# A change to a kernel

A Trainium2 kernel in raw Bass. Each change is traced through the code before it is run; then its result is given, and at the end why.

## The inputs

From the reference program:

~~~python
D_MODEL = 1024
BATCH = 1
SEQ = 512
DEPTH = 2
DEC_BATCH = 8
DEC_SEQ = 16
PAST_LEN = 1024
CHUNK = 64
A_HEADS = 16
A_HEAD_DIM = 64
A_WIDTH = A_HEADS * A_HEAD_DIM
A_DECAY_RANK = 64
A_ICLR_RANK = 64
A_GATE_RANK = 128
A_COLS = 3 * A_WIDTH + A_DECAY_RANK + A_ICLR_RANK + A_GATE_RANK
A_GN_EPS = 64e-5
B_HEADS = 4
B_KEY_DIM = 256
B_VAL_DIM = 512
B_QK_WIDTH = B_HEADS * B_KEY_DIM
B_V_WIDTH = B_HEADS * B_VAL_DIM
B_COLS = 2 * B_QK_WIDTH + 2 * B_V_WIDTH
GATE_COLS = 2 * D_MODEL
IN_COLS = A_COLS + B_COLS + GATE_COLS
FFN_HIDDEN = 4 * D_MODEL
ROPE_BASE = 10000.0
NORM_EPS = 1e-6
kernel_name = 'hybrid_rwkv7_retention_streaming_encoder_step'
_drawn_inputs = setup_inputs
def setup_inputs(seed: int = 0) -> dict:
    key = jax.random.key(seed)
    ks = jax.random.split(key, 32)
    f32 = jnp.float32
    def nrm(i, shape, scale):
        return jax.random.normal(ks[i], shape, f32) * scale
    return {
        'x_prompt': nrm(0, (BATCH, SEQ, D_MODEL), 1.0),
        'x_sample': nrm(1, (DEC_BATCH, DEC_SEQ, D_MODEL), 1.0),
        'state_shift': nrm(2, (DEPTH, DEC_BATCH, A_COLS), 1.0),
        'state_rwkv': nrm(3, (DEPTH, DEC_BATCH, A_HEADS, A_HEAD_DIM, A_HEAD_DIM), 0.3),
        'state_ret': nrm(4, (DEPTH, DEC_BATCH, B_HEADS, B_KEY_DIM, B_VAL_DIM), 0.3),
        'c_prompt': nrm(5, (BATCH, D_MODEL), 1.0),
        'c_sample': nrm(6, (DEC_BATCH, D_MODEL), 1.0),
        'ada_w': nrm(7, (DEPTH, D_MODEL, 6 * D_MODEL), 0.5 * D_MODEL ** -0.5),
        'ada_b': nrm(8, (DEPTH, 6 * D_MODEL), 0.02),
        'norm_pre': 1.0 + nrm(9, (DEPTH, 2, D_MODEL), 0.02),
        'norm_post': 1.0 + nrm(10, (DEPTH, 2, D_MODEL), 0.02),
        'w_in': nrm(11, (DEPTH, D_MODEL, IN_COLS), D_MODEL ** -0.5),
        'a_mu': jax.random.uniform(ks[12], (DEPTH, A_COLS), f32, 0.0, 1.0),
        'a_w0': jax.random.uniform(ks[13], (DEPTH, A_WIDTH), f32, -6.0, -1.0),
        'a_w2': nrm(14, (DEPTH, A_DECAY_RANK, A_WIDTH), 0.1),
        'a_a0': nrm(15, (DEPTH, A_WIDTH), 0.1),
        'a_a2': nrm(16, (DEPTH, A_ICLR_RANK, A_WIDTH), 0.5 * A_ICLR_RANK ** -0.5),
        'a_g2': nrm(17, (DEPTH, A_GATE_RANK, A_WIDTH), A_GATE_RANK ** -0.5),
        'a_kk': 0.85 + nrm(18, (DEPTH, A_WIDTH), 0.05),
        'a_ka': 1.0 + nrm(19, (DEPTH, A_WIDTH), 0.05),
        'a_rk': nrm(20, (DEPTH, A_HEADS, A_HEAD_DIM), 0.1),
        'a_ln_w': 1.0 + nrm(21, (DEPTH, A_WIDTH), 0.02),
        'a_ln_b': nrm(22, (DEPTH, A_WIDTH), 0.02),
        'w_branch_a': nrm(23, (DEPTH, A_WIDTH, D_MODEL), A_WIDTH ** -0.5),
        'w_branch_b': nrm(24, (DEPTH, B_V_WIDTH, D_MODEL), B_V_WIDTH ** -0.5),
        'w_out': nrm(25, (DEPTH, D_MODEL, D_MODEL), D_MODEL ** -0.5),
        'w_ffn_up': nrm(26, (DEPTH, D_MODEL, FFN_HIDDEN), D_MODEL ** -0.5),
        'w_ffn_down': nrm(27, (DEPTH, FFN_HIDDEN, D_MODEL), FFN_HIDDEN ** -0.5),
    }
def setup_inputs(seed=0):
    import zlib
    import numpy as np
    out = dict(_drawn_inputs(seed))
    spreads = {}
    factors = {'norm_post': 4.794, 'a_ln_w': 8.0, 'a_ln_b': 8.0}
    for name, (base, spread) in spreads.items():
        noise = np.random.default_rng([zlib.crc32(name.encode()), seed]).standard_normal(out[name].shape)
        drawn = base * np.exp(spread * noise) if base else spread * noise
        out[name] = __import__('jax').numpy.asarray(drawn.astype(out[name].dtype))
    for name, factor in factors.items():
        out[name] = (out[name] * factor).astype(out[name].dtype)
    return out
~~~

## The kernel

This version passes the check below. Parts that the changes do not touch are left out, as marked.

~~~python
import numpy as np
import concourse.bass as bass
from concourse import mybir
from contextlib import ExitStack
F32 = mybir.dt.float32
F32R = mybir.dt.float32r
ACT = mybir.ActivationFunctionType
ALU = mybir.AluOpType
D = 1024
DEPTH = 2
SEQ, DEC_B, DEC_T, PAST = 512, 8, 16, 1024
TOK = SEQ + DEC_B * DEC_T
HALF = TOK // 2
NBLK = TOK // 128
PB = SEQ // 128
KD = D // 128
# ... lines 17 to 26 left out
SCR = 20508
C_ID, C_BD, C_ONE = 0, 128, 256
# ... lines 29 to 81 left out
        g = 1.0 - 2.0 ** (-5.0 - h)
        d = np.arange(SEQ)[None, :] - i[:, None]
        k[:, K_MW + SEQ * h:K_MW + SEQ * (h + 1)] = np.where(d >= 0, g ** np.maximum(d, 0), 0) * scale
        d = i[None, :] - i[:, None]
        k[:, K_MS + 128 * h:K_MS + 128 * (h + 1)] = np.where((d >= 0) & same, g ** np.maximum(d, 0), 0) * scale
        k[:, K_QD + DEC_T * h:K_QD + DEC_T * (h + 1)] = g ** (np.arange(DEC_T) + 1.0)
        for b in range(PB):
            k[:, K_KP + PB * h + b] = g ** (SEQ - 1.0 - (128 * b + i)) * scale
        for e in range(2):
            k[:, K_KS + 2 * h + e] = np.where(i // DEC_T % 2 == e, g ** (DEC_T - 1.0 - i % DEC_T), 0) * scale
    return c, k
Z_ALL = 12 * RH
GATE0 = Z_ALL + 8
SPILLED = Z_ALL + 16
STORED = SPILLED - 2
FILLS = ["fa"] + [f"f{p}" for p in range(PAIRS)] + ["fz"]
OWN_TILES = dict(zip(FILLS, [3, 6] + [7] * (PAIRS - 2) + [10, 3]))
POINTS = {"in": 2, "v": 1, "s": 1, "y": 1, "x": 1, "t": 1, "z": 1, "lt": 0, "la": 2, "lb": 2, "lb6": 1, "uw": 1, "ca": 1, "cb": 1, "cb3": 3, "pre": 1, "pre1": 2, "pre2": 2, "post": 2, "end": 99}
def filler(l, name):
    g = number_jobs()[0][l, name]
    first = sum(OWN_TILES[n] for n in FILLS[:FILLS.index(name)])
    out = [("own", first + i) for i in range(OWN_TILES[name])]
    if name[1].isdigit() and int(name[1]) < PAIRS - 1:
        out[1:1] = [("rkv", i) for i in range(3)]
    return [(g + i, *o) for i, o in enumerate(out)]
def jobs_of_layer():
    jobs = [("lora", 2, 8, "a"), ("rkv0", 3, 8, "a")]
    jobs += [(n, OWN_TILES[n] + 3 * (n[1].isdigit() and int(n[1]) < PAIRS - 1), 8, "a") for n in FILLS]
    jobs.append(("ba", 8, 8, "v"))
    for h in range(RH):
        jobs.append((f"bb{h}", 8, 4, "v"))
    jobs.append(("out", 8, 8, "v"))
    for f in range(8):
        jobs.append((f"up{f}", 4, 8, "a"))
        jobs.append((f"down{f}", 8, 4, "v"))
    return jobs
def number_jobs():
    start, freed_by, kt = {}, [], []
    for l in range(DEPTH):
        for name, n, k, by in jobs_of_layer():
            start[l, name] = len(freed_by)
            freed_by += [by] * n
            kt += [k] * n
    return start, freed_by, kt
def rw_groups(lv):
    return (0, 1, 2) if lv < S_LEVELS else (0, 1)
def group_blocks(g):
    return range(4 * g, min(4 * g + 4, 2 * NBLK))
TURNS = (("v", 4), ("v", 0), ("v", 1), ("v", 2), ("v", 3), ("k", 4, 0), ("k", 1, 2), ("k", 3))
STEPS = [(b, k) for b in (0, 1, 4, 5) for k in range(2)]
LEVEL_GROUPS = [f"{lv}.{g}" for lv in range(1, LEVELS) for g in rw_groups(lv)]
STAGES = {
    "pe_tr": [f"{w}{b}" for b in range(NBLK) for w in "ts"],
    "pe_in": ["z", "lt0", "lt1", "lt2"] + [f"{w}{lv}.{g}" for lv in range(1, LEVELS) for w in "TX" for g in rw_groups(lv)] + ["uw"],
    "pe_gn": ["gn1", "rows", "over", "gate"],
    "pe_pr": ["wi0", "wi1", "ss", "kb", "bs"],
    "pe_ch": ["new0", "sT", "u1", "new1", "su", "u2", "us", "new2", "u3", "new3", "y", "snew", "spo", "sout"],
    "ve_tr": [n for b in range(NBLK) for n in [f"s{2 * b}", f"s{2 * b + 1}"] + [f"e{b // 2}"] * (b % 2 or b == PB)],
    "ve_in": ["x0.0", "x0.1", "x0.2"] + [f"T{n}" for n in LEVEL_GROUPS],
    "ve_gn": ["yc", "var", "gr", "gm", "ya"],
    "ve_pr": ["sk", "kr", "rk", "kb", "bo", "ea", "ab"],
    "ve_ch": ["u0", "ss1", "u1", "ss2", "u2", "u4", "ss3", "um", "u3", "ss4", "snew"],
    "ac_tr": [f"t{b}" for b in range(NBLK)],
    "ac_in": ["z"] + [f"X{n}" for n in LEVEL_GROUPS] + ["uw"],
    "ac_gn": ["sq", "sd"],
    "ac_pr": ["sig0", "sig1", "sq", "nr", "ea", "exp"],
    "ac_ch": ["sT", "su", "y", "spo", "sout"],
    "pe_rt": [f"a{i}" for i in range(8)] + ["st0", "s0", "s1", "st1", "s2", "s3", "st2", "s4", "y0", "st3", "y1", "st4", "y2", "x0", "y3",
                                           "st5", "x1", "st6", "x2", "st7", "ys", "x3", "sp0", "rs", "sp1", "xs"],
    "ve_rt": ["ks", "st0", "p0", "p1", "st1", "p2", "p3", "st2", "p4", "st3", "r0", "r1", "st4", "r2", "m0", "r3", "st5", "m1", "lo0",
              "st6", "m2", "lo1", "st7", "m3", "lo2", "r4", "lo3", "m4", "lo4"],
    "ac_rt": [f"a{i}" for i in range(8)] + ["sd0", "sd1", "e0", "sd2", "e1", "sd3", "e2", "e3", "hi0", "hi1", "hi2", "sq4", "sd4", "e4", "sp0",
                                            "hi3", "sp1", "hi4"],
    "ve_ro": ["rope"],
}
ADA_N = 256
ADA_LAYER = 6 * D // ADA_N
ADA_FIRST = 2 * D // ADA_N
ADA_OUT = (0, 0, 2, 2, 2, 2, 2, 2)
ADA_POST, ADA_PRE = 4, 1
# ... lines 162 to 167 stand in the diff
    return [f"{name}.{i}" for i in range(8)]
def pre_marks(tag):
    out = []
    for j in range(5):
        out += [f"hx{tag}.{j}"] * (j < 4) + [f"h{tag}.{j - 1}"] * (j > 0)
    return out
def count_marks(head, tail):
    out = []
    for l in range(DEPTH):
        out += [(l, n) for n in head(l)]
        out += [(l, n) for n in tail(l)]
    assert len(set(out)) == len(out)
    return {k: n + 1 for n, k in enumerate(out)}
def marks_pe():
    return count_marks(lambda l: (["par", "ct"] + [f"x{b}" for b in range(NBLK)]) * (l == 0) + ["n0", "n0b"],
                       lambda l: ["mix", "mixb", "nsh", "n1", "n1b"] + ["next"] * (l < DEPTH - 1) + ["ffn", "ffnb"] + four("o") * (l == DEPTH - 1))
def marks_ve():
    return count_marks(lambda l: ["q0", "var0", "rs0"] + pre_marks("0") + ["lora"],
                       lambda l: ["mg0", "mg1", "ms0", "mg2", "ms1", "mg3", "ms2", "ms3", "qm", "varm", "rsm"] + four("xm") + ["x1", "q1", "var1", "rs1"] + pre_marks("1") + ["mod2"] * (l == 0) + ["qf", "varf", "rsf"] + four("xf") + ["x2"])
def marks_ac():
    return count_marks(lambda l: (["silu", "par", "ct"] + [f"x{b}" for b in range(NBLK)] + four("sq0") + ["sd0", "mod"] if l == 0 else four("sq0") + ["sd0"]) + four("hi0") + ["lora"],
                       lambda l: ["mh0", "mh1", "mh2", "mh3"] + eight("sqm") + ["mod1"] * (l == 0) + ["sdm", "nsh"] + four("sq1") + ["sd1"] + four("hi1") + ["mod2"] * (l == 0) + ["next"] * (l < DEPTH - 1) + eight("sqf") + ["sdf"] + ["modn"] * (l < DEPTH - 1) + four("o") * (l == DEPTH - 1))
def build(nc, io, outs, scratch):
    START, FREED_BY, KT = number_jobs()
    TILES = len(FREED_BY)
    PEV, VEV, ACV = marks_pe(), marks_ve(), marks_ac()
    def freed(g, by):
        return FREED_BY[:g].count(by)
    with ExitStack() as ctx:
        def sb(name, cols, dt=F32):
            return ctx.enter_context(nc.sbuf_tensor(name, [128, cols], dt))
        def sem(name):
            return ctx.enter_context(nc.semaphore(name))
        h_hi, h_lo = sb("h_hi", KD * TOK, F32R), sb("h_lo", KD * TOK, F32R)
        r_hi, r_lo = sb("r_hi", 4 * TOK, F32R), sb("r_lo", 4 * TOK, F32R)
        w_raw, w_hi, w_lo = sb("w_raw", 2 * D), sb("w_hi", 2 * D, F32R), sb("w_lo", 2 * D, F32R)
        c1 = sb("c1", NC1)
        par = sb("par", 162)
        mod = sb("mod", 48 * NSTREAM)
        mulp = sb("mulp", 4 * 8 * NSTREAM)
        nsh = sb("nsh", A_T * NSTREAM)
        psh = sb("psh", A_T * DEC_B)
        lw = sb("lw", 2 * D)
        acc = sb("acc", KD * TOK)
        ct = sb("ct", 8 * 32)
        scr = sb("scr", SCR)
        ps = ctx.enter_context(nc.psum_tensor("ps", [128, 8, 512], F32))
        def tiles(buf, n=TOK):
            return buf[:].rearrange("p (t n) -> p t n", n=n)
        H = (tiles(h_hi), tiles(h_lo))
        R = (tiles(r_hi), tiles(r_lo))
        WR, WH, WL = (b[:].rearrange("p (s k n) -> p s k n", s=2, n=128) for b in (w_raw, w_hi, w_lo))
        ACC = tiles(acc)
        ident, bones, ones = c1[:, C_ID:C_ID + 128], c1[:, C_BD:C_BD + 128], c1[:, C_ONE:C_ONE + 128]
        MOD = mod[:].rearrange("p (t s) -> p t s", s=NSTREAM)
        MUL = mulp[:].rearrange("p (w t s) -> p w t s", w=4, s=NSTREAM)
        NSH = nsh[:].rearrange("p (t s) -> p t s", s=NSTREAM)
        PSH = psh[:].rearrange("p (t s) -> p t s", s=DEC_B)
        P_ADA, P_PRE, P_POST, P_MU = 0, 48, 64, 80
        P_W0, P_A0, P_KK, P_KA, P_RK, P_LW, P_LB = (106 + 8 * i for i in range(7))
        def cut(at, cols, n=None):
            v = scr[:, at:at + cols]
            return (v.rearrange("p (t n) -> p t n", n=n) if n else v), at + cols
        X, at = cut(0, KD * TOK, TOK)
        S1, at = cut(at, KD * TOK, TOK)
        XR, at2 = cut(at, NBLK * D, D)
        TM, at3 = cut(at, 2 * TOK, TOK)
        FT, at3 = cut(at3, 2 * TOK, TOK)
        RS, at3 = cut(at3, TOK)
        RT = RS[:, 0:2 * NBLK].rearrange("p (b q) -> p b q", q=2)
        at4 = 2 * KD * TOK + 8192
        PR, at4 = cut(at4, 256)
        CR, at4 = cut(at4, D)
        SH2, at4 = cut(at4, 2 * 128, 128)
        CT = ct[:].rearrange("p (k n) -> p k n", n=32)
        AWS, at4 = cut(2 * KD * TOK + 3200, 2 * KD * ADA_N, KD * ADA_N)
        NSR, at4 = cut(at4, 7 * 128)
        TM0, _ = cut(2 * KD * TOK, KD * ADA_N)
        assert at4 <= 2 * KD * TOK + 8192
        ROW, _ = cut(SCR - 2 * ADA_N, 2 * ADA_N, ADA_N)
# ... lines 248 to 292 left out
        ZT, _ = cut(SCR - 2 * TOK, 2 * TOK, TOK)
# ... lines 294 to 312 left out
        H_MW, H_MS, H_QD, H_KP, H_KS = (C2[:, 2 * TOK + a:2 * TOK + a + n] for a, _, n in HEAD_CONSTS)
        cosT, sinT = C2[:, 0:TOK], C2[:, TOK:2 * TOK]
        MS, _ = cut(2 * KD * TOK, KD * TOK, TOK)
        G1, _ = cut(KD * TOK, KD * TOK, TOK)
# ... lines 317 to 319 left out
        ve_order, ac_order = sem("ve_order"), sem("ac_order")
# ... lines 321 to 330 left out
        ada_used, ada_row, ada_turned = sem("ada_used"), sem("ada_row"), sem("ada_turned")
# ... lines 332 to 348 left out
        def two_banks(b):
            return ps[:, b:b + 2, 0:HALF]
# ... lines 351 to 357 left out
        def weight_of(l, name, i):
            if name == "lora":
# ... lines 360 to 366 left out
            if name in FILLS:
                _, kind, i = filler(l, name)[i]
# ... lines 369 to 381 left out
        def job_tiles(eng, l, name, tile, peel=0):
            g0 = START[l, name]
            n = dict((j[0], j[1]) for j in jobs_of_layer())[name]
            if n < 8 or name in FILLS or name == "ba":
                for i in range(n):
                    tile(g0 + i, i, (g0 + i) % 2)
                return
            for i in range(peel):
                tile(g0 + i, i, (g0 + i) % 2)
            with eng.Fori(peel // 2, n // 2) as turn:
                for s in range(2):
                    tile(turn * 2 + (g0 + s), turn * 2 + s, (g0 + s) % 2)
# ... lines 394 to 396 left out
        def part_of(l, name, emit, each=1):
            tiles_, units = units_in(name)
            at_ = [0]
            def point(where):
                count = POINTS[where if where in POINTS else where.rstrip("0123456789")] * each
                for _ in range(min(count, tiles_ * units - at_[0])):
# ... lines 403 to 416 left out
        def _(sp):
# ... lines 418 to 442 left out
            for l in range(DEPTH):
                if l == 0:
                    for n in range(ADA_FIRST):
                        if n == 4:
                            load_tile(l, "lora")
# ... lines 448 to 451 left out
                for name, *_ in jobs_of_layer()[l == 0:]:
                    load_tile(l, name)
        @block.gpsimd
        def _(po):
# ... lines 456 to 547 left out
                            wait_stage(po, "ac_rt", n, "sp1")
                        po.dma_start(outs[4][l, 0, h, 128 * k:128 * k + 128], YT[:, 2 if k == 0 else 0]).then_inc(kp_out, 16)
                    if h < RH - 1:
                        state(h + 1, 2)
                        wait_stage(po, "ve_rt", n, "lo4")
                        gates(h + 1)
                wait_stage(po, "ve_rt", RH * l + RH - 1, "lo4")
                po.wait_ge(kp_out, 32 * RH * (l + 1))
                for i in range(3):
                    po.wait_ge(sr_out[i], 16 * ((32 * (l + 1) - i + 2) // 3))
                po.wait_ge(m_out, 16 * (l + 1))
                for t in range(KD):
                    if t >= 3:
                        po.wait_ge(psum_read_v, freed(START[l, f"bb{RH - 1}"] + t - 2, "v"))
                    po.dma_start(G1[:, t], scratch["z"][Z_ALL + t]).then_inc(m_in[t], 16)
                    po.dma_start(MS[:, t], scratch["m"][:, t]).then_inc(m_in[t], 16)
                wait_mark(po, "ve", l, "mg3")
                po.dma_start(X, scratch["x"]).then_inc(x_back, 16)
                if l == 0:
                    for m in range(ADA_FIRST, ADA_AHEAD + 2):
                        ada_load(m)
                if l == 0:
                    for m in range(ADA_AHEAD + 2, ADA_AHEAD + ADA_POST + 2):
                        ada_load(m)
                wait_mark(po, "ac", l, "nsh")
                for g in range(4):
                    n = min(7, A_T - 7 * g) * 128
                    po.dma_start(outs[2][l][:, 896 * g:896 * g + n], NSR[32 * g:32 * g + 1, 0:n]).then_inc(sh_out, 16)
                    po.dma_start(outs[5][l][:, 896 * g:896 * g + n], NSR[32 * g + 1:32 * g + NSTREAM, 0:n]).then_inc(sh_out, 16)
                if l == 0:
                    for m in range(ADA_AHEAD + ADA_POST + 2, 2 * ADA_LAYER):
                        ada_load(m)
            for j in range(4):
                wait_mark(po, "ac", DEPTH - 1, f"o.{j}")
                cols = slice(256 * j, 256 * j + 256)
                po.dma_start(outs[0][0].rearrange("(b p) n -> p b n", p=128)[:, :, cols], XR[:, 0:PB, cols]).then_inc(y_out, 16)
                po.dma_start(outs[1].rearrange("b t n -> (b t) n")[:, cols], XR[:, PB, cols]).then_inc(y_out, 16)
            po.wait_ge(y_out, 16 * 8)
            po.wait_ge(sh_out, 128 * DEPTH)
        @block.tensor
        def _(pe):
            mark_n = [0]
            def mark(ins, *key):
                mark_n[0] += 1
                assert PEV[key] == mark_n[0], (key, mark_n)
                ins.then_inc(pe_mark, 1)
            def mm(out, lhsT, rhs, start=True, stop=True):
                return pe.matmul(out, lhsT, rhs, start=start, stop=stop, skip_group_check=True)
            def tr(out, in_):
                n = in_.shape[0]
                return pe.transpose(out, in_, c1[0:n, C_ID:C_ID + n])
            def psum_clear(g):
                pe.wait_ge(psum_read_a, freed(g, "a"))
                if freed(g, "v"):
                    pe.wait_ge(psum_read_v, freed(g, "v"))
            def operand_of(name, k, part):
                in_r = k < 4 if name == "ba" else int(name[2:]) % 2 if name[:2] == "bb" else name[:2] == "do"
                return (R if in_r else H)[part][:, k]
            ada_n, to_turn = [0], []
            def ada_turn():
                m = to_turn.pop()
                pe.wait_ge(ada_row, m + 1)
                for j in range(2):
                    t = 2 * (m % ADA_LAYER) + j
                    last = mm(ps[:, turned_bank(m), NSTREAM * t:NSTREAM * t + NSTREAM], ROW[:, m % 2, 128 * j:128 * j + 128], c1[:, C_SEL:C_SEL + NSTREAM])
                last.then_inc(ada_turned, 1)
            def ada(count):
                for m in range(ada_n[0], ada_n[0] + count):
                    if m < ADA_FIRST:
                        pe.wait_ge(ada_first[m], 16)
                    else:
                        pe.wait_ge(ada_in[m % 2], 16 * ((m - ADA_FIRST) // 2 + 1))
                    if m >= 2:
                        pe.wait_ge(ada_row, m - 1)
                    w = ada_tile(m)
                    for k in range(KD):
                        g = 32 * (k % 4)
                        last = mm(ps[g:g + 32, 4 + m % 2, 0:ADA_N], CT[:, k], w[:, k], k < 4, k >= 4)
                    last.then_inc(ada_used, 1)
                    if to_turn:
# ... lines 628 to 633 stand in the diff
                by = FREED_BY[g0]
                def operand(k, part):
                    return operand_of(name, k, part)
                behind = name in ("rkv0", "out") or name[:2] in ("bb", "do") or (name[:2] == "up" and name != "up0")
                if not behind or parts:
                    psum_clear(g0)
                def step(s, k):
                    for n_, (w, x) in enumerate(((WH, operand(k, 0)), (WH, operand(k, 1)), (WL, operand(k, 0)))):
                        for hf in range(2):
                            last = mm(ps[:, 2 * s + hf, 0:HALF], w[:, s, k], x[:, HALF * hf:HALF * hf + HALF],
                                      start=(k == 0 and n_ == 0), stop=(k == kt - 1 and n_ == 2))
                    return last
                def high_step(s, k):
                    for w in (WH, WL):
                        for hf in range(2):
                            mm(ps[:, 2 * s + hf, 0:HALF], w[:, s, k], operand(k, 0)[:, HALF * hf:HALF * hf + HALF], k == 0 and w is WH, False)
                def low_step(s, k):
                    for hf in range(2):
                        last = mm(ps[:, 2 * s + hf, 0:HALF], WH[:, s, k], operand(k, 1)[:, HALF * hf:HALF * hf + HALF], False, k == kt - 1)
                    return last
                if parts and name[:2] == "bb":
                    pe.wait_ge(lo_done, g0 + 2)
                    for hf, part in enumerate(parts):
                        wait_stage(pe, "ve_rt", *part)
                        for t in range(2):
                            s = (g0 + t) % 2
                            for k in range(kt):
                                for n_, (w, x) in enumerate(((WH, 0), (WH, 1), (WL, 0))):
                                    last = mm(ps[:, 2 * s + hf, 0:HALF], w[:, s, k], operand(k, x)[:, HALF * hf:HALF * hf + HALF],
                                              start=(k == 0 and n_ == 0), stop=(k == kt - 1 and n_ == 2))
                            if hf == 1:
                                last.then_inc(mm_done, 1)
# ... lines 666 to 671 stand in the diff
                                high_step((g0 + t) % 2, k)
                        wait_mark(pe, "ve", *part)
                        for t in range(2):
                            for k in (2 * j, 2 * j + 1):
                                last = low_step((g0 + t) % 2, k)
                            if j == len(parts) - 1:
                                last.then_inc(mm_done, 1)
                def tile(g, i, s):
                    if parts and isinstance(i, int) and i < 2:
                        return
                    pe.wait_ge(lo_done, g + 1)
                    if not isinstance(i, int) or i >= 2:
                        pe.wait_ge(psum_read_a if by == "a" else psum_read_v, i + (freed(g0, by) - 1))
                    elif behind:
                        psum_clear(g - 1)
                    for k in range(kt):
                        if name[:2] == "do" and isinstance(i, int) and i == 0:
                            pe.wait_ge(tmp_used, 32 * l + 4 * int(name[-1]) + k + 1)
                        last = step(s, k)
                    last.then_inc(mm_done, 1)
                if beside:
                    for i in range(8):
                        tile(g0 + i, i, (g0 + i) % 2)
                        beside(i)
                else:
                    job_tiles(pe, l, name, tile, 2)
            def channel_sums(mat, src, n, bank):
                for hf in range(2):
                    for i in range(n):
                        last = mm(ps[:, bank + hf, 0:HALF], mat, src[:, i, HALF * hf:HALF * hf + HALF], i == 0, i == n - 1)
                return last
            stage_n = {n: 0 for n in STAGES}
            def done(ins, stage, n, name):
                stage_n[stage] += 1
                assert stage_value(stage, n, name) == stage_n[stage], (stage, n, name)
                ins.then_inc(stage_sem[stage], 1)
            def head_sums(src):
                for b in range(NBLK):
                    last = mm(token_rows[:, b], src[:, block_of(b)], c1[:, C_HM:C_HM + 2])
                return last
            def over_channels(rows):
                for b in range(NBLK):
                    last = tr(five_blocks(5)[:, block_of(b)], rows[:, block_of(b)])
                return last
            def units_of(l, name, each=1):
                g0, units = START[l, name], units_in(name)[1]
                def unit(i, q):
                    g = g0 + i
                    if q == 0:
                        pe.wait_ge(lo_done, g + 1)
                        psum_clear(g)
                    for k in (2 * q, 2 * q + 1):
                        if i == 0 and name == "ba":
                            pe.wait_ge(ya_lo, PAIRS * l + max(4, k + 1))
                        for n_, (w, part) in enumerate(((WH, 0), (WH, 1), (WL, 0))):
                            for hf in range(2):
                                last = mm(ps[:, hf, 0:HALF], w[:, g % 2, k], operand_of(name, k, part)[:, HALF * hf:HALF * hf + HALF],
                                          start=(k == 0 and n_ == 0), stop=(q == units - 1 and k == 2 * q + 1 and n_ == 2))
                    if q == units - 1:
                        last.then_inc(mm_done, 1)
                return part_of(l, name, unit, each)
            def prepare(l, p):
                n, ch = PAIRS * l + p, block_of(p)
                lora2 = lambda bank, q, hf: mm(ps[:, bank, 0:HALF], lw[half(q), ch], ZL[half(q), 0, HALF * hf:HALF * hf + HALF])
                if p:
                    wait_stage(pe, "ac_in", n - 1, "z")
                if p >= 2:
                    wait_stage(pe, "ve_gn", n - 2, "ya")
                lora2(5, 0, 0)
                done(lora2(6, 1, 0), "pe_pr", n, "wi0")
                yield
                wait_stage(pe, "ac_pr", n, "sig0")
                lora2(7, 0, 1)
                done(lora2(5, 1, 1), "pe_pr", n, "wi1")
                yield
                wait_stage(pe, "ac_pr", n, "sq")
                done(head_sums(t1), "pe_pr", n, "ss")
                yield
                yield
                wait_stage(pe, "ve_pr", n, "kr")
# ... lines 752 to 754 left out
                done(channel_sums(bones, t1[:, None, :], 1, 5), "pe_pr", n, "bs")
                yield
            def group_norm(l, p):
# ... lines 758 to 762 left out
                done(channel_sums(bones, yb[:, None, :], 1, 5), "pe_gn", n, "gn1")
# ... lines 764 to 774 left out
                for hf in range(2):
                    last = mm(ps[:, 5 + hf, 0:HALF], lw[:, D + 128 * p:D + 128 * p + 128], ZL[:, 1, HALF * hf:HALF * hf + HALF])
# ... lines 777 to 780 left out
            def beside_of(l, p):
                if p:
                    yield from group_norm(l, p - 1)
                else:
                    for _ in range(8):
# ... lines 786 to 788 left out
            def rwkv(l, p):
# ... lines 790 to 823 left out
                for g in range(3):
                    W("ve_tr", f"e{g}")
                    for m in group_blocks(g):
                        for d in range(2):
                            last = mm(ps[half(d), 2 + g, 64 * (m % 4):64 * (m % 4) + 64], LTI[half(d), m, half(d)], ident[half(d), half(d)])
# ... lines 829 to 876 left out
                for c in range(PB):
                    if c:
# ... lines 879 to 882 left out
                        if c == 2:
                            W("ac_ch", "su")
                            for q in range(2):
                                last = mm(ps[:, 2 + q, 64 * PB:64 * PB + 64], SU[half(q), :], ident[half(q), half(q)], False, True)
# ... lines 887 to 934 left out
                for _ in side:
# ... lines 936 to 1108 left out
            for l in range(DEPTH):
# ... lines 1110 to 1131 left out
                gemm(l, "lora", [(l, f"h0.{j}") for j in range(4)])
                gemm(l, "rkv0")
                wait_mark(pe, "ac", l, "lora")
                pe.wait_ge(lw_in, 48 * (l + 1))
                point = units_of(l, "fa")
                for i, _ in enumerate(prepare(l, 0)):
# ... lines 1138 to 1142 left out
                for _ in group_norm(l, PAIRS - 1):
# ... lines 1144 to 1153 left out
                for t in range(A_T):
                    g, j = 32 * (t // 7), t % 7
                    last = mm(ps[g:g + NSTREAM, 2 + j // 4, 128 * (j % 4):128 * (j % 4) + 128], NSH[:, t], ident)
# ... lines 1157 to 1185 left out
        def _(ac):
# ... lines 1187 to 1201 left out
            def ada_rows(count):
                for m in range(ada_n[0], ada_n[0] + count):
# ... lines 1204 to 1208 left out
                ada_n[0] += count
# ... lines 1210 to 1214 left out
            def gemm(l, name, beside=None):
                g0, n, kt = START[l, name], *next((j[1], j[2]) for j in jobs_of_layer() if j[0] == name)
                t0 = 32 * l + (4 * int(name[2:]) if name[:2] == "up" else 0)
                def tile(g, i, s):
                    par_ = i % 2 if isinstance(i, int) else (s - g0) % 2
                    if FREED_BY[g0] == "a":
                        ac.wait_ge(mm_done, g + 1)
                        src = two_banks(2 * s)
                        if name == "lora":
# ... lines 1224 to 1233 left out
            def job_tail(l, name, tile, beside):
                g0 = START[l, name]
# ... lines 1236 to 1238 left out
                if beside:
                    for i in range(8):
                        both(g0 + i, i, (g0 + i) % 2)
# ... lines 1242 to 1251 left out
            def job_tiles_ve(eng, l, name, tile):
                g0 = START[l, name]
                n, kt = next((j[1], j[2]) for j in jobs_of_layer() if j[0] == name)
                if n != 8:
                    for i in range(n):
                        tile(g0 + i, i, (g0 + i) % 2)
                    return
                cur_kt[0] = kt
                for i in range(2):
                    tile(g0 + i, i, (g0 + i) % 2)
                with eng.Fori(1, n // 2 - 1) as turn:
                    for s in range(2):
                        tile(turn * 2 + (g0 + s), turn * 2 + s, (g0 + s) % 2)
                for i in range(n - 2, n):
                    tile(g0 + i, i, (g0 + i) % 2)
# ... lines 1267 to 1318 left out
            def high_parts_of(l, name, each):
                g0, units = START[l, name], units_in(name)[1]
                def beside(i, q):
                    if q == units - 1:
                        split_next(g0 + i, (g0 + i) % 2)
                return part_of(l, name, beside, each)
            def prepare(l, p):
                n = PAIRS * l + p
                col = lambda c: par[:, c + p:c + p + 1]
                lo_, hi_ = slice(0, HALF), slice(HALF, TOK)
                wait_stage(ac, "pe_pr", n, "wi0")
                do(lam[:, lo_], ps[:, 5, 0:HALF], ACT.Sigmoid, bias=col(P_W0))
                do(ic[:, lo_], ps[:, 6, 0:HALF], ACT.Sigmoid, bias=col(P_A0))
# ... lines 1332 to 1334 left out
                do(lam[:, hi_], ps[:, 7, 0:HALF], ACT.Sigmoid, bias=col(P_W0))
                do(ic[:, hi_], ps[:, 5, 0:HALF], ACT.Sigmoid, bias=col(P_A0))
# ... lines 1337 to 1376 left out
            def beside_of(l, p):
                if p:
                    yield from group_norm(l, p - 1)
                else:
                    for _ in range(8):
# ... lines 1382 to 1384 left out
            def rwkv(l, p):
# ... lines 1386 to 1451 left out
                for _ in side:
# ... lines 1453 to 1570 left out
            for l in range(DEPTH):
# ... lines 1572 to 1597 left out
                high_part(l, "0", START[l, "lora"])
                ac.wait_ge(x_out, 16 * (l + 1))
                wait_mark(ac, "ve", l, "h0.3")
                gemm(l, "lora")
                wait_mark(ac, "ve", l, "lora")
                do(ZL[0:64, 0], ZL[0:64, 0], ACT.Tanh)
                do(ZL[:, 1], ZL[:, 1], ACT.Sigmoid)
                mark(l, "lora")
# ... lines 1606 to 1608 left out
                for i, _ in enumerate(prepare(l, 0)):
# ... lines 1610 to 1614 left out
                for _ in group_norm(l, PAIRS - 1):
# ... lines 1616 to 1644 left out
                high_part(l, "1", START[l, "up0"])
# ... lines 1646 to 1672 left out
        def _(ve):
# ... lines 1674 to 1696 left out
            def gemm(l, name, beside=None):
                g0 = START[l, name]
                n, kt = next((j[1], j[2]) for j in jobs_of_layer() if j[0] == name)
                up0 = 32 * l + (4 * int(name[2:]) if name[:2] == "up" else 0)
                ga0 = freed(g0, "a")
                def tile(g, i, s):
                    par_ = i % 2 if isinstance(i, int) else (s - g0) % 2
                    src = two_banks(2 * s)
                    if name[:2] in ("bb", "ou", "do"):
# ... lines 1706 to 1709 left out
                        else:
                            ve.wait_ge(psum_read_v, i + (freed(g0, "v") - 7))
                            ve.tensor_tensor(dst, src, dst, ADD).then_inc(psum_read_v, 1)
                    elif name[:2] == "up":
# ... lines 1714 to 1716 left out
                        ve.wait_ge(up_sq, i + (up0 + 1))
# ... lines 1718 to 1723 left out
                if n != 8 or beside:
                    for i in range(n):
                        both(g0 + i, i, (g0 + i) % 2)
                    return
                cur_kt[0] = kt
                for i in range(2):
                    both(g0 + i, i, (g0 + i) % 2)
                with ve.Fori(1, n // 2 - 1) as turn:
                    for s in range(2):
                        both(turn * 2 + (g0 + s), turn * 2 + s, (g0 + s) % 2)
                for i in range(n - 2, n):
                    both(g0 + i, i, (g0 + i) % 2)
# ... lines 1736 to 1921 left out
            def beside_of(l, p):
                if p:
                    yield from group_norm(l, p - 1)
                else:
                    for _ in range(8):
# ... lines 1927 to 1929 left out
            def rwkv(l, p):
# ... lines 1931 to 1934 left out
                for b in range(NBLK):
# ... lines 1936 to 1943 left out
                    if b % 2 or b == PB:
                        g = b // 2
                        ms = slice(4 * g, 2 * b + 2)
                        tt(LTI[:, ms], LTI[:, ms], ident[:, None, :].to_broadcast([128, 2 * b + 2 - 4 * g, 128]), ADD)
# ... lines 1948 to 2013 left out
                for _ in side:
# ... lines 2015 to 2021 left out
            def rope(l, h):
# ... lines 2023 to 2025 left out
                for j in (0, 2):
                    for hf in range(2):
                        sl = slice(HALF * hf, HALF * hf + HALF)
# ... lines 2029 to 2046 left out
            def sums_of(l, name, each):
                g0, units = START[l, name], units_in(name)[1]
                def beside(i, q):
                    g = g0 + i
# ... lines 2051 to 2053 left out
                    if q == units - 1:
# ... lines 2055 to 2065 left out
                        else:
                            ve.wait_ge(psum_read_v, i + (freed(g0, "v") - 7))
# ... lines 2068 to 2070 left out
            def retention(l, h, own_turning):
# ... lines 2072 to 2106 left out
                for i in range(8):
# ... lines 2108 to 2112 left out
                    if i == 3:
                        point("in")
                        for _ in own_turning:
# ... lines 2116 to 2175 left out
                for _ in turning:
# ... lines 2177 to 2179 left out
            for l in range(DEPTH):
# ... lines 2181 to 2195 left out
                gemm(l, "lora")
# ... lines 2197 to 2199 left out
                mark(l, "lora")
                gemm(l, "rkv0")
                point = low_parts_of(l, "fa")
                for i, _ in enumerate(prepare(l, 0)):
# ... lines 2204 to 2209 left out
                for _ in group_norm(l, PAIRS - 1):
# ... lines 2211 to 2219 left out
                for _ in range(2):
# ... lines 2221 to 2284 left out
~~~

## The check

Each version is built for the chip and then run in the instruction-level simulator with its race detector on. The run must end, and the outputs must be finite and agree with the reference within bounds. A version can fail by a data race, a semaphore race, a deadlock, NaN or inf, wrong values, a read of memory that it has not written, or a refusal by the build. The simulator fills memory that was never written with NaN and refuses most reads of bytes that still belong to an earlier tile. The race detector takes semaphore waits and drains, with what follows from them, as order. Queue order serves between TensorE's matmuls and transposes, except in the row-tile case below; on another engine it does not order a compute instruction's write after an earlier compute instruction's read, whatever the distance. It also counts as data races, when nothing orders them, two engines on one PSUM bank and 32-partition quadrant, reads included; two matmuls from different row tiles of one tiling mode into one bank and quadrant; and two Pool instructions in which different Q7 cores both read or both write the same 16 partitions, the cores being counted from each operand's start partition. A wait on an engine's compute instruction covers its earlier compute instructions. Most reads of SBUF or PSUM bytes last written under another tensor's name are refused, padding included.

## Change 1, to the kernel above

~~~diff
--- before.py
+++ after.py
@@ -162,6 +162,7 @@
 ADA_UP, ADA_DOWN = (0, 2, 2, 2, 2, 2, 2, 2), (0, 2, 2, 1, 1, 1, 1, 1)
 ADA_AHEAD = ADA_FIRST + sum(ADA_OUT)
 assert ADA_AHEAD + ADA_POST + ADA_PRE + sum(ADA_UP + ADA_DOWN) == 2 * ADA_LAYER
+AWAKE = {"lora": (20, 14), "out": (20, 20), "up0": (10, 14)}
 def four(name):
     return [f"{name}.{j}" for j in range(4)]
 def eight(name):
@@ -628,6 +629,9 @@
                         ada_turn()
                     to_turn.append(m)
                 ada_n[0] += count
+            def keep_awake(count):
+                for _ in range(count):
+                    mm(ps[:, 6, 432:496], bones, ident[:, 0:64])
             def gemm(l, name, parts=(), beside=None):
                 g0 = START[l, name]
                 kt = dict((j[0], j[2]) for j in jobs_of_layer())[name]
@@ -666,6 +670,7 @@
                 elif parts:
                     pe.wait_ge(lo_done, g0 + 2)
                     for j, part in enumerate(parts):
+                        keep_awake(AWAKE[name][l] if j == 0 else 8 if j == 1 else 0)
                         wait_mark(pe, "ac", part[0], part[1].replace("ms", "mh").replace("h0.", "hi0.").replace("h1.", "hi1."))
                         for t in range(2):
                             for k in (2 * j, 2 * j + 1):
~~~

### Trace

1. Hunk 1 adds `AWAKE`, three names with one count per layer. Hunk 2 adds `keep_awake(count)`: PE matmuls into `ps[:, 6, 432:496]`, stationary `bones`, moving `ident[:, 0:64]`, start and stop both True, no semaphore. Hunk 3 calls it in the `elif parts:` loop before the `ac` mark wait: `AWAKE[name][l]` times for j 0, 8 times for j 1, none for j 2 and 3.

2. Lookup. Does a name reach `AWAKE[name][l]` without a key? The `bb` jobs with parts take `if parts and name[:2] == "bb"` first. The printed call with parts in this branch is `gemm(l, "lora", [(l, f"h0.{j}") for j in range(4)])`. The replacements `ms`, `h0.` and `h1.` in the wait name three families of marks, matching `lora`, `out` and `up0`. The other two calls are left out, but the families agree with the keys. The conditional expression parses as the AWAKE count, else 8, else 0.

3. Operands. `bones` is `c1[:, 128:256]`, and `ident[:, 0:64]` is part of `c1[:, 0:128]`. Both are F32 in SBUF, with 128 contraction rows. The output is 128 partitions by 64 fp32 columns, ending at 496 of 512, so one bank. For l=0, is `c1` loaded? PE uses `c1[:, C_SEL:...]` in `ada_turn` and needs constants for the tokens' transposes before `n0`. The load's wait is left out, but these uses precede `lora` on PE.

4. Accumulation bits. Start True clears the bits of all four quadrants of bank 6. The open groups around the call are the gemm's, in banks `2 * s + hf`, which are 0 to 3. At j 1 they are open after `low_step(..., k)` with k 0 and 1, stop not yet given, and bank 6 is outside them. `ada` accumulates in banks 4 and 5 and completes its k loop before returning. `ada_turn` writes each column group with start True and stop True, so a cleared bit costs it no later addition.

5. Bytes. With one prompt and eight decode streams NSTREAM is 9. A layer has 48 turned tiles, and `NSTREAM * t + NSTREAM` ends at 9 * 47 + 9 = 432. The new columns begin at 432, so live turned rows keep their values even if they are in bank 6. Nothing printed reads 432:496. Wrong values do not arise from this write.

6. Bank conflict, `lora`, l=0. Does another engine read bank 6 while PE runs 20 dummies? AC's marks run `sd0`, `mod`, then `hi0.0`, and the dummies are issued before PE waits `hi0.0`. The matmul's own waits are `lo_done` g0+2 and `psum_clear`, whose freed counts are 0 at g0=0. If `mod` copies from bank 6, nothing printed puts it ahead of the dummies. `turned_bank` is left out, as are lines 1110 to 1131, so this stays open.

7. `out`. `psum_clear(g0)` waits for every VE drain through the last `bb` job. Those products required `wait_stage(pe, "ve_rt", *part)`, so retention's drains are largely behind. Tiles 2 onwards with `beside` do the ada work, and `mod1` on AC comes after the `sqm` marks, which follow `out` tiles. Its reads come later than these dummies.

8. `up0`, l=0. The 8 dummies at j 1 precede PE's wait for `hi1.1`. AC may pass `hi1.3` and go to `mod2` meanwhile. Before `up0`, ADA_AHEAD 22 plus 4 gives 26 ada tiles, about 25 turned with the lag of one. The 24 of layer 0 are therefore likely available, and `ada_turned` need not order `mod2` behind the dummies. If layer 0's turned bank is 6, this is a conflict. If it is 7 and bank 6 holds layer 1, then tile 24 sits in 6 below column 432, its reader `modn` comes after `sdf`, and all is ordered. The definition is left out.

9. `lora`, l=1. `modn` precedes layer 1's `sd0` on AC. The norm's PE step that follows `sd0` precedes the dummies, subject to the unseen wait. The norm broadcast's own bank (`n0b`, `n1b`) is left out as well.

10. PE neighbours. Dummies carry no increment, so no semaphore value changes and no wait can be met early or starve. The same full-array matmul form is used, so PE writes among themselves keep queue order; the Trainium skill states that matmuls complete in program order.

11. Weighing. Lookup, operands, bits, bytes and semaphores close. The one live risk is a bank 6 reader, certain only if layer 0's turned rows or the norm broadcast are there. The riskiest access is `ps[:, 6, 432:496]` beside `mod` and `mod2`, with its closing line left out. No printed line shows a reader of bank 6 at these points, so a narrow pass is forecast, a data race being the alternative.

Verdict before the run: it passes the check (chance of passing: 56 in 100).

### Result

The version failed with a data race.

~~~text
PsumBankConflict: PSUM bank conflict (core 0): Activation READ(ps) and the earlier PE WRITE(ps) both use PSUM bank 6, partitions 0-31, and nothing orders them: the earlier instruction is PE instruction #152 and engine Activation is only synchronized with PE instructions through #142.
Prior Instruction I-2643 :  PE Matmult out=[dt.float32@ps_set+3504:[[4096, 128], [1, 64]]] in=[dt.float32@c1_set:[[2126, 128], [1, 64]], dt.float32@c1_set+128:[[2126, 128], [1, 128]]] start_tensor_calc=True stop_tensor_calc=True tile_size=(128, 128) tile_position=(0, 0) 
Current Instruction I-31522 : ACT Activation wait:S[ada_turned]>=8 out=[dt.float32@mod_set:[[432, 128], [1, 144]]] in=[dt.float32@ps_set+3072:[[4096, 128], [1, 144]], 0, 1, 0] func=ActivationFunctionType.Copy  update:S[ac_order]++1
~~~

## Trying a fix

Step 6 of the trace left this pair open. The PE write in the message is a dummy from `keep_awake` at offset 3504, bank 6 column 432; the Activation read at 3072, bank 6 columns 0 to 143, waits only for `ada_turned` >= 8. That wait covers PE through #142, and the dummy is #152.

~~~diff
--- before.py
+++ after.py
@@ -630,7 +630,7 @@
                     to_turn.append(m)
                 ada_n[0] += count
-            def keep_awake(count):
+            def keep_awake(count, first):
                 for _ in range(count):
-                    mm(ps[:, 6, 432:496], bones, ident[:, 0:64])
+                    mm(ps[:, 0, 432:496], bones, ident[:, 0:64], first, first)
             def gemm(l, name, parts=(), beside=None):
                 g0 = START[l, name]
@@ -671,5 +671,5 @@
                     pe.wait_ge(lo_done, g0 + 2)
                     for j, part in enumerate(parts):
-                        keep_awake(AWAKE[name][l] if j == 0 else 8 if j == 1 else 0)
+                        keep_awake(AWAKE[name][l] if j == 0 else 8 if j == 1 else 0, j == 0)
                         wait_mark(pe, "ac", part[0], part[1].replace("ms", "mh").replace("h0.", "hi0.").replace("h1.", "hi1."))
                         for t in range(2):
~~~

Bank 0 belongs to the product's own first tiles: `psum_clear` orders its earlier drains, and later drains wait for `mm_done`. This also removes the `up0` dummies from bank 6. At j 1 start is False, so the open sums in columns 0 to 319 keep their bits. Columns 432 to 495 lie outside the drains. The remaining risk is a left-out norm reader of bank 0 that only the `hi` mark orders against PE, since PE waits for that mark after the j 0 dummies. Chance of passing: 77 in 100.

The patched version passed the check.

The run confirms that bank 0 serves for the dummies at `lora`, `out` and `up0` in both layers; it was not run on a chip. The patch cures the fault: the dummies stay before each `ac` mark wait, with their counts unchanged, so nothing of the change is given up. The move and the start flag passed together, so the need for False at j 1 was not tested alone. That no left-out norm step reads bank 0 without an order against the dummies was a guess from lines that are not printed; the run reported no such pair.

## Why change 1 failed

The rule, from the check's text, is that bank and quadrant count, not columns. The Trainium skill's page "PSUM — Partial Sum Buffer" agrees: a TensorE write and a ScalarE read collide at disjoint columns too, and the reader mostly gets wrong data. Before the change, no PE write to bank 6 stood between the turned rows' last counted product and the copy without an order. On a chip, such an overlap in time raises `PSUM_COLLISION` and can spoil the copied values.

The trace in hindsight. Step 6 asked the right question and left it open. Step 11 then counted this as a pass: "No printed line shows a reader of bank 6". The printed code pointed to one. Gemms use banks 0 to 3, `ada` uses 4 and 5, and the dummies start at column 432 = 48 * 9, exactly where step 5 ended the turned rows. That start makes sense if bank 6 holds those rows. The AC order `sd0`, `mod`, `hi0.0` then leaves the copy unordered, because PE waits for AC only after the dummies.

Step 5's "Wrong values do not arise from this write" is false on a chip, where a collision can corrupt the read even at other columns.

Step 8 used ADA_AHEAD 22. It is 8 + 12 = 20, as the `assert` confirms (20 + 4 + 1 + 14 + 9 = 48), so 24 tiles come before ADA_PRE and about 23 are turned with the lag. With the one tile of `ADA_PRE` it is 25 tiles and about 24 turned, so its conclusion that all 24 tiles of layer 0 are likely turned before `up0` can stand. The run stopped at the first conflict, so its message says nothing of `mod2` at `up0`. The patched version has no dummy in bank 6.

To carry over. When a filler matmul is added to a PSUM bank, list every other engine's reads and writes of that bank and quadrant, whatever their columns, and find the wait that orders each one against it. If none is found, forecast a bank conflict.
